# A change to a kernel

A Trainium2 kernel in Tile. Each change is traced through the code before it is run; then its result is given, and at the end why.

## The inputs

From the reference program:

~~~python
D_MODEL = 1024
BATCH = 1
SEQ = 256
DEPTH = 1
MIX_WIDTH = D_MODEL
RWKV_WIDTH = MIX_WIDTH // 2
POOL_WIDTH = MIX_WIDTH - RWKV_WIDTH
HEAD_SIZE = 64
N_HEADS = RWKV_WIDTH // HEAD_SIZE
D_DECAY_LORA = max(32, int(round(1.8 * RWKV_WIDTH ** 0.5 / 32)) * 32)
D_AAA_LORA = max(32, int(round(1.8 * RWKV_WIDTH ** 0.5 / 32)) * 32)
D_GATE_LORA = max(32, int(round(0.6 * RWKV_WIDTH ** 0.8 / 32)) * 32)
POOL_WINDOWS = (2, 4, 8, 16)
N_POOL_GROUPS = len(POOL_WINDOWS)
POOL_GROUP = POOL_WIDTH // N_POOL_GROUPS
D_FF = 256 * ((8 * D_MODEL // 3 + 255) // 256)
SPLIT_SIZES = (RWKV_WIDTH, RWKV_WIDTH, RWKV_WIDTH, D_DECAY_LORA, D_AAA_LORA, D_GATE_LORA, POOL_WIDTH)
RWKV_COLS = sum(SPLIT_SIZES[:6])
IN_COLS = sum(SPLIT_SIZES)
RMS_EPS = 1e-6
GN_EPS = 64e-5
L2_EPS = 1e-12
MIX_WIDTH_2 = D_MODEL
HEAD_DIM = 64
SWA_Q_HEADS = 8
SWA_KV_HEADS = 2
SWA_GROUP = SWA_Q_HEADS // SWA_KV_HEADS
WINDOW = 128
BLOCK = 128
DIFF_HEADS = 4
DIFF_VDIM = 2 * HEAD_DIM
Q_BLOCK = 128
def setup_inputs(seed=0):
    out = dict(first_inputs(seed))
    for name, value in second_inputs(seed + 1).items():
        if name != "x":
            out[name + "_2"] = value
    return out
def setup_inputs(seed=0):
    import zlib
    import numpy as np
    out = dict(_drawn_inputs(seed))
    spreads = {}
    factors = {'w_lora_up': 5.965,
     'a0': 3.165,
     'ln_b': 2.758,
     'g_mix_2': 3.094,
     'sinks_2': 8.0,
     'g_diff_2': 5.406,
     'g_cross_2': 8.0,
     'g_mem_2': 8.0,
     'g_mlp_2': 9.703,
     'g_final_2': 7.953}
    for name, (base, spread) in spreads.items():
        noise = np.random.default_rng([zlib.crc32(name.encode()), seed]).standard_normal(out[name].shape)
        drawn = base * np.exp(spread * noise) if base else spread * noise
        out[name] = __import__('jax').numpy.asarray(drawn.astype(out[name].dtype))
    for name, factor in factors.items():
        out[name] = (out[name] * factor).astype(out[name].dtype)
    return out
~~~

## The kernel

This version passes the check below. Parts that the changes do not touch are left out, as marked.

~~~python
import math
from contextlib import ExitStack
import concourse.bass as bass
import concourse.tile as tile
from concourse import mybir
from concourse._compat import with_exitstack
F32 = mybir.dt.float32
F32R = mybir.dt.float32r
BF16 = mybir.dt.bfloat16
I32 = mybir.dt.int32
AF = mybir.ActivationFunctionType
ALU = mybir.AluOpType
# ... lines 13 to 15 left out
P = 128
S = 256
D = 1024
KC = D // P
FF = 2816
FC = FF // P
FF2 = 4096
FC2 = FF2 // P
NPAIR = 4
CH = 64
NCH = S // CH
KAPPA = math.exp(-0.5)
# ... lines 28 to 33 stand in the diff
_o = 0
for _n in _VEC1024:
    PC[_n] = _o
    _o += 8
for _n in _VEC512:
    PC[_n] = _o
    _o += 4
for _n in ("mu_r", "mu_k", "mu_v"):
    PC[_n] = _o
    _o += 4
for _n, _w in (("mu_wa", 1), ("mu_g", 1), ("g_diff_2", 1), ("lams", 4), ("sinks", 8)):
    PC[_n] = _o
    _o += _w
NPC = _o
# ... lines 48 to 55 left out
for _n, _w in (("bd", 128), ("cen", 128), ("id2", 64), ("ms", 64), ("mi", 64), ("m16", 64), ("m32", 64), ("uu", 256), ("icnt", 64)):
    CR[_n] = (_o, _o + _w)
    _o += _w
NCR = _o
QC = {"wl": (0, 512), "al": (512, 1024), "gl": (1024, 1536), "wp": (1536, 2048)}
NQ = 2048
W_IN_COLS = (
# ... lines 63 to 69 stand in the diff
T_FFN_UP = tiles_of([(0, 8)], [(128 * i, 128 * i + 128) for i in range(FC)])
T_FFN_DN = tiles_of([(0, 8), (8, 8), (16, 6)], [(128 * i, 128 * i + 128) for i in range(8)])
T_WIN = tiles_of([(0, 8)], W_IN_COLS)
T_OUT = [(k0, 4, c, c + 256) for k0 in (4, 0) for c in range(0, 1024, 256)]
T_OUT2 = [(k0, 4, c, c + 256) for k0 in (0, 4) for c in range(0, 1024, 256)]
T_IN2 = (
# ... lines 76 to 83 left out
T_UP = tiles_of([(0, 8)], [(128 * i, 128 * i + 128) for i in range(FC2)])
T_DN = tiles_of([(8 * k, 8) for k in range(4)], [(128 * i, 128 * i + 128) for i in range(8)])
class Stream:
    def __init__(self, nc, pools, ap, tiles):
        self.nc, self.pools, self.ap, self.tiles = nc, pools, ap, list(tiles)
        self.at, self.off = 0, 0
    def next(self):
        nc = self.nc
        raw_pool, hi_pool, lo_pool = self.pools
        k0, nk, c0, c1 = self.tiles[self.at]
        self.at += 1
        w = c1 - c0
        n = nk * w
        raw = raw_pool.tile([P, WT], F32, tag="raw", name="raw")
        nc.sync.dma_start(raw[:, :n], self.ap[self.off : self.off + P * n].rearrange("(p n) -> p n", p=P))
        self.off += P * n
        hi = hi_pool.tile([P, WT], F32R, tag="hi", name="hi")
        lo = lo_pool.tile([P, WT], F32R, tag="lo", name="lo")
        nc.scalar.copy(hi[:, :n], raw[:, :n])
        nc.vector.tensor_tensor(lo[:, :n], raw[:, :n], hi[:, :n].bitcast(F32), op=ALU.subtract)
        view = lambda t: t[:, :n].rearrange("p (k c) -> p k c", k=nk)
        return k0, nk, view(hi), view(lo)
# ... lines 106 to 111 stand in the diff
    tmp = ctx.enter_context(tc.tile_pool(name="tmp", bufs=2))
    wraw = ctx.enter_context(tc.tile_pool(name="wraw", bufs=3))
    whi = ctx.enter_context(tc.tile_pool(name="whi", bufs=4))
    wlo = ctx.enter_context(tc.tile_pool(name="wlo", bufs=4))
    ps_mm = ctx.enter_context(tc.tile_pool(name="ps_mm", bufs=4, space=PSUM))
    ps_sm = ctx.enter_context(tc.tile_pool(name="ps_sm", bufs=4, space=PSUM))
    dram = ctx.enter_context(tc.tile_pool(name="dram", bufs=1, space=DRAM))
    wpools = (wraw, whi, wlo)
    def bank(pool=None, name="bank"):
        pool = pool or ps_sm
        return pool.tile([P, 512], F32, tag="b", name=name)
    def mmbank():
        return bank(ps_mm, "mmb")
    par = cons.tile([P, NPC], F32, name="par")
# ... lines 126 to 130 left out
    def pv(name, j=0, w=1):
        return par[:, PC[name] + j : PC[name] + j + w]
# ... lines 133 to 143 left out
    def lookup(name, *args, **kw):
        if table["set"] != name:
            load = A.preload_act_table_set(name).ins
            for u in table["users"]:
                tc.add_manual_dep(load, u.name, NOSYNC, reason="table set")
            table.update(set=name, load=load, users=[])
        ins = A.activation(*args, **kw).ins
        tc.add_manual_dep(ins, table["load"].name, NOSYNC, reason="table set")
        table["users"].append(ins)
    LNEXP = "natural_log_exp_and_others"
    SIGTANH = "sigmoid_and_others"
    SILU = "silu_and_others"
    def rsqrt(mean, eps, n=S, name="rs", pool=None):
        pool = pool or tmp
        l = tmp.tile([P, n], F32, tag="rs_l", name="rs_l", bufs=1)
        y = tmp.tile([P, n], F32, tag="rs_y", name="rs_y", bufs=1)
        lookup(LNEXP, l, mean, AF.Ln, bias=EPS[eps])
        lookup(LNEXP, y, l, AF.Exp, scale=-0.5)
        t = tmp.tile([P, n], F32, tag="rs_t", name="rs_t", bufs=1)
        V.scalar_tensor_tensor(t, mean, float(eps), y, op0=ALU.add, op1=ALU.mult)
        V.tensor_tensor(t, t, y, op=ALU.mult)
        V.tensor_scalar(t, t, -0.5, 1.5, op0=ALU.mult, op1=ALU.add)
        r = pool.tile([P, n], F32, tag=name, name=name, bufs=2 if name == "rs" else 1)
        V.tensor_tensor(r, t, y, op=ALU.mult)
        return r
    def split(dst, j, src, scale=None, eng_hi=None):
        hi, lo = dst[:, j, 0, :], dst[:, j, 1, :]
        if scale is None:
            A.copy(hi, src)
            V.tensor_tensor(lo, src, hi.bitcast(F32), op=ALU.subtract)
        else:
            A.mul(hi, src, scale)
            V.scalar_tensor_tensor(lo, src, scale, hi.bitcast(F32), op0=ALU.mult, op1=ALU.subtract)
    def new_act(name):
        return act.tile([P, KC, 2, S], F32R, tag="act", name=name)
    class SumSq:
        def __init__(self, n=KC):
            self.acc = tmp.tile([P, S], F32, tag="ss_acc", name="ss_acc")
            self.n, self.at = n, 0
# ... lines 183 to 189 stand in the diff
                    A.activation(self.last, src, AF.Square, scale=scale)
            else:
                dst = self.acc
                if self.at:
                    dst = tmp.tile([P, S], F32, tag="ss_sq", name="ss_sq")
                if scale is None:
                    G.tensor_tensor(dst, src, src, op=ALU.mult)
                else:
                    t = tmp.tile([P, S], F32, tag="ss_t", name="ss_t", bufs=1)
                    G.tensor_scalar(t, src, scale, None, op0=ALU.mult)
                    G.tensor_tensor(dst, t, t, op=ALU.mult)
                if self.at:
                    G.tensor_tensor(self.acc, self.acc, dst, op=ALU.add)
            self.at += 1
        def mean(self):
            b = bank()
            PE.matmul(b[:, :S], lhsT=cgv("ones"), rhs=self.acc, start=True, stop=False)
            PE.matmul(b[:, :S], lhsT=cgv("ones"), rhs=self.last, start=False, stop=True)
            return b[:, :S]
    def mm3(dst, hi, lo, x, k, first, last):
        xh, xl = x[:, k, 0, :], x[:, k, 1, :]
# ... lines 211 to 220 stand in the diff
        if xnew is not None:
            split(xnew, j, xj, gain)
        for s, g in ss:
            s.add(xj, g)
    xa = new_act("xa")
    sq0 = act.tile([P, KC, S], F32, tag="act", name="sq0")
    for j in range(KC):
        split(xa, j, xT[:, j, :], pv("ffn1_norm", j))
        G.tensor_tensor(sq0[:, j, :], xT[:, j, :], xT[:, j, :], op=ALU.mult)
# ... lines 230 to 234 left out
    def swiglu(x, norm, n_gate, n_up, n_dn, xnew, gain, ss, mid=None):
# ... lines 236 to 238 left out
        with tc.tile_pool(name="h", bufs=1) as hp, tc.tile_pool(name="ht", bufs=2) as ht:
            h = hp.tile([P, FC, 2, S], F32R, name="h")
            for f in range(FC):
# ... lines 242 to 245 left out
                if f == 0:
                    rstd = norm()
# ... lines 248 to 258 left out
            for j in range(KC):
                b = mmbank()
                for _ in range(3):
                    k0, nk, hi, lo = sd.next()
                    for k in range(nk):
                        mm3(b[:, :S], hi[:, k, :], lo[:, k, :], h, k0 + k, k0 + k == 0, k0 + k == FC - 1)
                residual(j, b[:, :S], 0.5, gain(j), xnew, [(s, g(j) if g else None) for s, g in ss])
    one1 = cons.tile([1, 1], F32, name="one1")
    G.memset(one1, 1.0)
    def per_token(rs, name):
        b = bank()
        for t in range(2):
            PE.matmul(b[:, t : t + 1], lhsT=rs[0:1, t * P : (t + 1) * P], rhs=one1, start=True, stop=True)
# ... lines 272 to 278 stand in the diff
                dst = banks[t]
                for k in range(nk):
                    xh, xl = (x[:, k0 + k, s, t * P : (t + 1) * P] for s in (0, 1))
                    f, l = k0 + k == 0, k0 + k == KC - 1
# ... lines 283 to 288 stand in the diff
        nonlocal mg
        mg = new_act("mg")
        with tc.tile_pool(name="memp", bufs=2) as mp:
            for j in range(KC):
                mt = mp.tile([P, S], F32, name="memT")
# ... lines 294 to 310 stand in the diff
    y = None
    xc = None
    kv_ctx = ExitStack()
    with ExitStack() as rs_ctx:
        rk = rs_ctx.enter_context(tc.tile_pool(name="rk", bufs=1))
        early = ExitStack()
        re_ = early.enter_context(tc.tile_pool(name="re", bufs=1))
        rt = early.enter_context(tc.tile_pool(name="rt", bufs=16))
        def big(name, pool=None):
            return (pool or rk).tile([P, NPAIR, S], F32, name=name)
        def t256(name, w=S):
            return rt.tile([P, w], F32, tag="t", name=name)
# ... lines 323 to 326 left out
        def crv(name):
            return cr[:, CR[name][0] : CR[name][1]]
        def qv(name):
            return qm[:, QC[name][0] : QC[name][1]]
        def hmm(dst, lhsT, rhs, first=True, last=True):
            for h in range(2):
                sl = slice(h * 64, h * 64 + 64)
                PE.matmul(dst[sl], lhsT=lhsT[sl], rhs=rhs[sl], start=first, stop=last, skip_group_check=True)
        st = Stream(nc, wpools, a["win"], T_WIN)
        def shift(ps, np_, mu, dst):
            p = t256("sh_p", S + 1)
            G.memset(p[:np_, 0:1], 0.0)
            V.tensor_tensor(p[:np_, 1:], ps, rstd[:np_], op=ALU.mult)
# ... lines 340 to 390 stand in the diff
            Di, Dv, De = t256("Di"), t256("Dv"), t256("De")
            v2 = lambda x: x.rearrange("p (t s) -> p t s", t=2)
            dm = t256("dm", NCH)
            lookup(LNEXP, v2(Di), cum[:, :, 0, :], AF.Exp, scale=-KAPPA)
            lookup(LNEXP, v2(Dv), cum[:, :, 0, :], AF.Exp, scale=KAPPA)
            lookup(LNEXP, v2(De), cum[:, :, 1, :], AF.Exp, scale=-KAPPA)
            lookup(
                LNEXP,
                dm.rearrange("p (t c) -> p t c", t=2),
                cum[:, :, 1, :].rearrange("p t (c s) -> p t c s", c=2)[:, :, :, 0],
                AF.Exp,
# ... lines 402 to 433 stand in the diff
                bvw = b.rearrange("p (c e t) -> p c e t", c=NCH, e=2)
                for c in range(NCH):
                    hmm(bvw[:, c], lhs[:, p, c * CH : (c + 1) * CH], aqc[:, :, c, :])
            for b, dA, dM in ((bb, AbT, MbT), (bk2, AkT, MkT)):
# ... lines 438 to 478 stand in the diff
        def rows(d, h):
            return d[:, h, 0 : CH * CH].rearrange("u (s t) -> s u t", t=CH)
        def blocks(d):
            fl = d.rearrange("u h n -> (u h n)")
            return bass.AP(fl.tensor, fl.offset, [[HS // 4, P], [CH, 16], [1, 16]])
        def units(tl):
            return tl.rearrange("p a (c t) -> p (a c) t", t=CH)
# ... lines 486 to 509 left out
        for i, src in enumerate((TU, GU)):
            dZ = dram.tile([NU, 2, HS], F32, name=f"dZ{i}")
            for h in range(2):
                G.dma_start(rows(dZ, h), zt[:64, None, 0:CH].to_broadcast((64, NU, CH)))
            A.dma_start(blocks(dZ), src)
            t_ = tgg[:, i]
            for h in range(2):
                A.dma_start(units(t_[h * 64 : (h + 1) * 64]), rows(dZ, h))
            TG.append(t_)
# ... lines 519 to 643 stand in the diff
    def rope_tables():
      with tc.tile_pool(name="rope", bufs=1) as rp:
        posi = rp.tile([P, S], I32, name="posi")
        A.dma_start(posi, a["pos"].partition_broadcast(P))
        ang = rp.tile([P, S], F32, name="ang")
        G.tensor_copy(ang, posi)
        G.tensor_scalar(ang, ang, cgv("invf"), None, op0=ALU.mult)
        n = rp.tile([P, S], F32, name="n")
        MAGIC = 12582912.0
        G.tensor_scalar(n, ang, 1.0 / (2 * PI), None, op0=ALU.mult)
        G.tensor_scalar(n, n, MAGIC, None, op0=ALU.add)
        G.tensor_scalar(n, n, MAGIC, None, op0=ALU.subtract)
# ... lines 656 to 668 left out
        G.tensor_tensor(ang, ang, t, op=ALU.add)
# ... lines 670 to 672 left out
    ss, ssg = SumSq(), SumSq()
# ... lines 674 to 678 left out
    with ExitStack() as at_ctx:
        ak = at_ctx.enter_context(tc.tile_pool(name="ak", bufs=1))
        at = at_ctx.enter_context(tc.tile_pool(name="at", bufs=2))
# ... lines 682 to 698 left out
        o2 = new_act("o2")
        st = Stream(nc, wpools, a["win2"], T_IN2)
        def rope(b, pool, name, bufs=None):
            t1 = at.tile([P, S], F32, tag="ro1", name="ro1")
# ... lines 703 to 720 left out
        V.tensor_tensor(mean2, ssg.mean(), r1, op=ALU.mult)
        V.tensor_tensor(mean2, mean2, r1, op=ALU.mult)
        r2 = rsqrt(mean2, 1e-5, name="rs_2", pool=ak)
        rho = ak.tile([P, S], F32, name="rho")
        V.tensor_tensor(rho, r1, r2, op=ALU.mult)
# ... lines 726 to 728 left out
        V.tensor_tensor(crs, cosT, rho, op=ALU.mult)
        srs = ak.tile([P, S], F32, name="srs")
        V.tensor_tensor(srs, sinT, rho, op=ALU.mult)
# ... lines 732 to 735 left out
        for c in range(2):
            bs = [mmbank(), mmbank()]
# ... lines 738 to 753 left out
        def exps(bs, negm):
            e = at.tile([P, 2, 384], F32, tag="e", name="e")
            den = at.tile([P, 2, 2], F32, tag="den", name="den")
            for h in range(2):
                for bl_ in range(2):
                    lookup(
                        LNEXP, e[:, h, BLK[bl_]], bs[h][:, BLK[bl_]], AF.Exp,
                        bias=negm[:, h, bl_ : bl_ + 1], scale=0.125, accum_out=den[:, h, bl_ : bl_ + 1],
# ... lines 762 to 771 left out
        def swa(g, q):
            bs = [scores(q, kaM, h, 0) for h in range(2)]
# ... lines 774 to 795 left out
        def diff(h, q, kM):
            bs = [scores(q, kM, c, 1) for c in range(2)]
# ... lines 798 to 817 left out
            b2 = bank()
            PE.matmul(b2[:, :S], lhsT=cgv("ones128"), rhs=sq, start=True, stop=True)
            rd = rsqrt(b2[:, :S], 1e-5)
            on = at.tile([P, S], F32, tag="on", name="on")
            V.scalar_tensor_tensor(on, bO[:, :S], gd, rd, op0=ALU.mult, op1=ALU.mult)
            split(o2, 4 + h, on)
        for g in range(4):
            if g < 3:
                b = mmbank()
                proj_tile(st, xd, b[:, :S])
                qa.append(rope(b, at, "qr", 3))
            swa(g, qa[g])
        for h in range(4):
            b = mmbank()
            proj_tile(st, xd, b[:, :S])
            kM = masked(rope(b, at, "kr"), "kdM", 2)
            b = mmbank()
            proj_tile(st, xd, b[:, :S])
# ... lines 836 to 842 stand in the diff
            qc = at.tile([P, 2, S], F32, tag="qc", name="qc")
            bq = [mmbank(), mmbank()]
            for i in range(2):
                proj_tile(st, xe, bq[i][:, :S])
            if h == 0:
                rstd = rsqrt(ss.mean(), 1e-5)
            for i in range(2):
                V.tensor_tensor(qc[:, i, :], bq[i][:, :S], rstd, op=ALU.mult)
            bS_ = bank()
# ... lines 852 to 874 left out
            for i in range(2):
                for mt in range(2):
                    PE.matmul(
                        bO[:, i * S : (i + 1) * S],
                        lhsT=Vm[:, mt, h * 256 + i * P : h * 256 + (i + 1) * P],
                        rhs=pT[:, mt, :],
                        start=mt == 0,
                        stop=mt == 1,
                    )
            for i in range(2):
# ... lines 885 to 891 stand in the diff
        st = Stream(nc, wpools, a["up"], T_UP)
        sd = Stream(nc, wpools, a["dn"], T_DN)
        ahead = []
        for f_ in range(2):
            ahead.append(mmbank())
            proj_tile(st, xf, ahead[f_][:, :S])
        rstd = rsqrt(ss.mean(), 1e-5)
# ... lines 899 to 910 left out
        ss = SumSq()
        for j in range(KC):
            b = mmbank()
            for _ in range(4):
                k0, nk, hi, lo = sd.next()
# ... lines 916 to 921 left out
        rstd = rsqrt(ss.mean(), 1e-5)
        for j in range(KC):
            (G if j in (1, 4, 6) else V).tensor_tensor(og[:, 1, j, :], og[:, 0, j, :], rstd, op=ALU.mult)
            if j in (3, 5, 7):
                js = slice({3: 0, 5: 4, 7: 6}[j], j + 1)
# ... lines 927 to 951 left out
    same = (p[:, None] // 64) == (p[None, :] // 64)
# ... lines 953 to 964 left out
    put(cr, CR, "icnt", np.tile(cnt.reshape(1, 64), (P, 1)))
    return cg, cb, cr
def _layout(i):
# ... lines 968 to 971 left out
    par = np.zeros((P, NPC), f)
# ... lines 973 to 1008 left out
    def pair(o1, o2):
# ... lines 1010 to 1044 left out
~~~

## The check

Each version is built for the chip and then run in the instruction-level simulator with its race detector on. The run must end, and the outputs must be finite and agree with the reference within bounds. A version can fail by a data race, a semaphore race, a deadlock, NaN or inf, wrong values, a read of memory that it has not written, or a refusal by the build. The simulator fills memory that was never written with NaN and refuses most reads of bytes that still belong to an earlier tile. Tile gives a tile its slot at its first write; tiles of one tag take their slots in the order in which the code first writes them, while other ready work may be reordered; a deadlock over slots is found when the kernel is built.

## Change 1, to the kernel above

~~~diff
--- before.py
+++ after.py
@@ -28,6 +28,7 @@
 LAM_INIT = 0.8 - 0.6 * math.exp(-0.3 * 0)
 PI = math.pi
 WT = 1024
+FILL = (64, 2, 4, 2, 1, 2, 3, 2, 2)
 _VEC1024 = ["ffn1_norm", "mix_norm", "ffn2_norm", "final_norm", "g_mix_2", "g_cross_2", "g_mem_2", "g_mlp_2", "g_final_2"]
 _VEC512 = ["a0", "k_k", "k_a", "r_k", "ln_w", "ln_b", "pool_scale"]
 PC = {}
@@ -63,7 +64,7 @@
     [(1536, 1600), (1600, 1696)]
     + [(512, 640), (0, 128), (1024, 1152), (640, 768), (128, 256), (1152, 1280)]
     + [(768, 896), (256, 384), (1280, 1408), (896, 1024), (384, 512), (1408, 1536)]
-    + [(1696 + 128 * i, 1824 + 128 * i) for i in range(4)]
+    + [(1696 + 128 * i, 1824 + 128 * i) for i in (3, 2, 1, 0)]
 )
 def tiles_of(kc, cols):
     return [(k0, nk, c0, c1) for c0, c1 in cols for k0, nk in kc]
@@ -106,6 +107,7 @@
 @with_exitstack
 def tile_kernel(ctx: ExitStack, tc: tile.TileContext, a, out: bass.AP, dump=None):
     nc = tc.nc
+    ctx.enter_context(tc.manual_schedule(engines={mybir.EngineType.PE}))
     V, A, G, PE = nc.vector, nc.scalar, nc.gpsimd, nc.tensor
     cons = ctx.enter_context(tc.tile_pool(name="cons", bufs=1))
     act = ctx.enter_context(tc.tile_pool(name="act", bufs=3))
@@ -183,7 +185,7 @@
         def add(self, src, scale=None):
             last = self.at == self.n - 1
             if last:
-                self.last = tmp.tile([P, S], F32, tag="ss_last", name="ss_last", bufs=1)
+                self.last = tmp.tile([P, S], F32, tag="ss_last", name="ss_last")
                 if scale is None:
                     A.activation(self.last, src, AF.Square)
                 else:
@@ -211,10 +213,26 @@
         PE.matmul(dst, lhsT=hi, rhs=xh, start=first, stop=False, skip_group_check=True)
         PE.matmul(dst, lhsT=hi, rhs=xl, start=False, stop=False, skip_group_check=True)
         PE.matmul(dst, lhsT=lo, rhs=xh, start=False, stop=last, skip_group_check=True)
-    def proj_tile(st, x, dst, m=P):
+    def g_proj(st, x, dst, m=P):
         k0, nk, hi, lo = st.next()
         for k in range(nk):
             mm3(dst, hi[:, k, :m], lo[:, k, :m], x, k0 + k, k0 + k == 0, k0 + k == KC - 1)
+            yield
+    def proj_tile(st, x, dst, m=P):
+        for _ in g_proj(st, x, dst, m):
+            pass
+    class Filler:
+        def __init__(self, *gens):
+            self.gens = list(gens)
+        def __call__(self, n):
+            while n > 0 and self.gens:
+                try:
+                    next(self.gens[0])
+                    n -= 1
+                except StopIteration:
+                    self.gens.pop(0)
+        def drain(self):
+            self(1 << 30)
     def residual(j, ps, scale, gain, xnew, ss, ssgain=None):
         xj = xT[:, j, :]
         V.scalar_tensor_tensor(xj, ps, float(scale), xj, op0=ALU.mult, op1=ALU.add)
@@ -272,7 +290,7 @@
         r = tmp.tile([P, 2], F32, tag=name, name=name, bufs=1)
         V.tensor_copy(r, b[:, :2])
         return r
-    def proj_n(st, x, banks, ntile):
+    def g_proj_n(st, x, banks, ntile):
         for i in range(ntile):
             k0, nk, hi, lo = st.next()
             for t in range(2):
@@ -283,6 +301,10 @@
                     PE.matmul(dst, lhsT=xh, rhs=hi[:, k, :], start=f, stop=False, skip_group_check=True)
                     PE.matmul(dst, lhsT=xl, rhs=hi[:, k, :], start=False, stop=False, skip_group_check=True)
                     PE.matmul(dst, lhsT=xh, rhs=lo[:, k, :], start=False, stop=l, skip_group_check=True)
+                    yield
+    def proj_n(st, x, banks, ntile):
+        for _ in g_proj_n(st, x, banks, ntile):
+            pass
     mg = None
     memss = SumSq()
     def memory_operand():
@@ -294,17 +316,35 @@
                 A.dma_start(mt, a["mem"][:, j, :])
                 split(mg, j, mt, pv("g_mem_2", j))
                 memss.add(mt)
-    def memory_kv(rm, rmN, KmT, Vm):
+    def g_memory_kv(rm, rmN, KmT, Vm):
         st = Stream(nc, wpools, a["ckv"], T_CKV)
         for j in range(KC):
             b = mmbank()
-            proj_tile(st, mg, b[:, :S])
+            yield from g_proj(st, mg, b[:, :S])
             V.tensor_tensor(KmT[:, j, :], b[:, :S], rm, op=ALU.mult)
         for j in range(4):
             bs = [mmbank(), mmbank()]
-            proj_n(st, mg, [b[:, :S] for b in bs], 2)
+            yield from g_proj_n(st, mg, [b[:, :S] for b in bs], 2)
             for t in range(2):
                 A.mul(Vm[:, t, j * 256 : (j + 1) * 256], bs[t][:, :S], rmN[:, t : t + 1])
+    def g_out_first(st, src, banks):
+        for q in range(4):
+            k0, nk, hi, lo = st.next()
+            for jj in range(2):
+                for k in range(nk):
+                    js = slice(jj * P, (jj + 1) * P)
+                    mm3(banks[q][:, jj * S : (jj + 1) * S], hi[:, k, js], lo[:, k, js], src, k0 + k, jj == 0 and k == 0, False)
+                    yield
+    def out_second(st, src, banks, scale, gain, xnew, ss):
+        for q in range(4):
+            k0, nk, hi, lo = st.next()
+            for jj in range(2):
+                for k in range(nk):
+                    js = slice(jj * P, (jj + 1) * P)
+                    mm3(banks[q][:, jj * S : (jj + 1) * S], hi[:, k, js], lo[:, k, js], src, k0 + k, False, k == nk - 1)
+            for jj in range(2):
+                j = 2 * q + jj
+                residual(j, banks[q][:, jj * S : (jj + 1) * S], scale, gain(j), xnew, [(s, None) for s in ss])
     xb = new_act("xb")
     ss = SumSq()
     swiglu(xa, first_rstd, "g1", "u1", "d1", xb, lambda j: pv("mix_norm", j), [(ss, None)], mid=memory_operand)
@@ -340,51 +380,32 @@
             d = t256("sh_d")
             G.tensor_tensor(d[:np_], p[:np_, :S], p[:np_, 1:], op=ALU.subtract)
             V.scalar_tensor_tensor(dst, d[:np_], mu, p[:np_, 1:], op0=ALU.mult, op1=ALU.add)
-        bwa, bgl = mmbank(), mmbank()
-        proj_tile(st, xb, bwa[:64, :S], 64)
-        proj_tile(st, xb, bgl[:96, :S], 96)
-        rstd = rsqrt(ss.mean(), 1e-6)
-        rm = rsqrt(memss.mean(), 1e-5, name="rs_m", pool=rk)
-        rmN = per_token(rm, "rmN")
-        pwa = re_.tile([P, S], F32, name="pwa")
-        shift(bwa[:64, :S], 64, par[:64, PC["mu_wa"] : PC["mu_wa"] + 1], pwa[:64])
-        pgl = re_.tile([P, S], F32, name="pgl")
-        shift(bgl[:96, :S], 96, par[:96, PC["mu_g"] : PC["mu_g"] + 1], pgl[:96])
-        tw = re_.tile([P, S], F32, name="tw")
-        G.memset(tw[32:33], 1.0)
-        lookup(SIGTANH, tw[:32], pwa[:32], AF.Tanh)
-        sgl = re_.tile([P, S], F32, name="sgl")
-        lookup(SIGTANH, sgl[:96], pgl[:96], AF.Sigmoid)
-        sig = re_.tile([P, 2, 512], F32, name="sig")
-        for t in range(2):
-            bz = bank()
-            PE.matmul(bz, lhsT=tw[:33, t * P : (t + 1) * P], rhs=qv("wl")[:33], start=True, stop=True)
-            lookup(SIGTANH, sig[:, t, :], bz, AF.Sigmoid)
+        def c4(ap):
+            return ap.rearrange("p (c t) -> p c t", c=NCH)
+        def bc(m, n=NCH):
+            return m[:, None, :].to_broadcast((P, n, m.shape[1]))
         aq = [rk.tile([P, 2, S], F32, name=f"aq{p}") for p in range(NPAIR)]
         bh, kh, vT = big("bh", re_), big("kh", re_), big("vT", re_)
         gl, gb = big("gl"), big("gb")
         f = rk.tile([P, NPAIR, NCH], F32, name="f")
         Vn, Bn, Kn = big("Vn"), big("Bn"), big("Kn")
         AbT, AkT, MbT, MkT = big("AbT"), big("AkT"), big("MbT"), big("MkT")
-        for p in range(NPAIR):
+        pwa = re_.tile([P, S], F32, name="pwa")
+        pgl = re_.tile([P, S], F32, name="pgl")
+        tw = re_.tile([P, S], F32, name="tw")
+        G.memset(tw[32:33], 1.0)
+        sgl = re_.tile([P, S], F32, name="sgl")
+        sig = re_.tile([P, 2, 512], F32, name="sig")
+        pair = [{} for _ in range(NPAIR)]
+        def proj_one(nm, p):
+            b = mmbank()
+            proj_tile(st, xb, b[:, :S])
+            dst = vT[:, p, :] if nm == "mu_v" else t256(nm)
+            pair[p][nm] = dst
+            return lambda: shift(b[:, :S], P, pv(nm, p), dst)
+        def cum_part(p):
+            bcum = bank()
             cs = slice(p * P, (p + 1) * P)
-            ba = bank()
-            PE.matmul(ba[:, :S], lhsT=qv("al")[32:64, cs], rhs=pwa[32:64], start=True, stop=True)
-            PE.matmul(ba[:, S:], lhsT=qv("gl")[:96, cs], rhs=sgl[:96], start=True, stop=True)
-            lookup(SIGTANH, bh[:, p, :], ba[:, :S], AF.Sigmoid, bias=pv("a0", p))
-            V.tensor_copy(gl[:, p, :], ba[:, S:])
-        def c4(ap):
-            return ap.rearrange("p (c t) -> p c t", c=NCH)
-        def bc(m, n=NCH):
-            return m[:, None, :].to_broadcast((P, n, m.shape[1]))
-        for p in range(NPAIR):
-            cs = slice(p * P, (p + 1) * P)
-            bk, br, bv = mmbank(), mmbank(), mmbank()
-            kp, rp_, vp = t256("kp"), t256("rp"), vT[:, p, :]
-            for b, nm, dst in ((bk, "mu_k", kp), (br, "mu_r", rp_), (bv, "mu_v", vp)):
-                proj_tile(st, xb, b[:, :S])
-                shift(b[:, :S], P, pv(nm, p), dst)
-            bcum = bank()
             for t in range(2):
                 PE.matmul(bcum[:, t * 256 : (t + 1) * 256], lhsT=sig[:, t, cs], rhs=crv("uu"), start=True, stop=True)
             cum = bcum.rearrange("p (t e s) -> p t e s", t=2, e=2)
@@ -402,32 +423,41 @@
                 scale=KAPPA,
             )
             V.tensor_tensor(f[:, p, 0 : NCH - 1], c4(Di)[:, 0 : NCH - 1, CH - 1], dm[:, 1:NCH], op=ALU.mult)
+            pair[p].update(Di=Di, Dv=Dv, De=De)
+        def key_part(p):
+            q = pair[p]
+            kp = q["mu_k"]
             sq = t256("sq")
             A.activation(sq, kp, AF.Square, scale=pv("k_k", p))
             bs = bank()
+            q["bs"] = bs
             PE.matmul(bs[:, :S], lhsT=crv("bd"), rhs=sq, start=True, stop=True)
             ms = t256("ms")
             V.tensor_scalar(ms, bs[:, :S], 1e-24 / 64, None, op0=ALU.max)
             rn = rsqrt(ms, 0.0)
             kk = t256("kk")
             V.scalar_tensor_tensor(kk, kp, pv("k_k", p), rn, op0=ALU.mult, op1=ALU.mult)
-            V.scalar_tensor_tensor(aq[p][:, 0, :], kk, -0.125, De, op0=ALU.mult, op1=ALU.mult)
-            V.tensor_tensor(aq[p][:, 1, :], rp_, Di, op=ALU.mult)
+            V.scalar_tensor_tensor(aq[p][:, 0, :], kk, -0.125, q["De"], op0=ALU.mult, op1=ALU.mult)
             t1 = t256("t1")
             V.scalar_tensor_tensor(t1, kk, 0.125, bh[:, p, :], op0=ALU.mult, op1=ALU.mult)
             t2 = t256("t2")
             V.tensor_scalar(t2, bh[:, p, :], -1.0, pv("k_a", p), op0=ALU.add, op1=ALU.mult)
-            G.tensor_tensor(bh[:, p, :], t1, Dv, op=ALU.mult)
+            G.tensor_tensor(bh[:, p, :], t1, q["Dv"], op=ALU.mult)
             kf = t256("kf")
             V.scalar_tensor_tensor(kf, t2, 1.0, kp, op0=ALU.add, op1=ALU.mult)
-            G.tensor_tensor(kh[:, p, :], kf, Dv, op=ALU.mult)
+            G.tensor_tensor(kh[:, p, :], kf, q["Dv"], op=ALU.mult)
+            V.tensor_tensor(aq[p][:, 1, :], q["mu_r"], q["Di"], op=ALU.mult)
             t3 = t256("t3")
-            V.scalar_tensor_tensor(t3, rp_, pv("r_k", p), kf, op0=ALU.mult, op1=ALU.mult)
-            PE.matmul(bs[:, S:], lhsT=crv("bd"), rhs=t3, start=True, stop=True)
+            V.scalar_tensor_tensor(t3, q["mu_r"], pv("r_k", p), kf, op0=ALU.mult, op1=ALU.mult)
+            q["t3"] = t3
+        def bonus_part(p):
+            bs = pair[p]["bs"]
+            PE.matmul(bs[:, S:], lhsT=crv("bd"), rhs=pair[p]["t3"], start=True, stop=True)
             t4 = t256("t4")
-            V.scalar_tensor_tensor(t4, bs[:, S:], 64.0, vp, op0=ALU.mult, op1=ALU.mult)
+            V.scalar_tensor_tensor(t4, bs[:, S:], 64.0, vT[:, p, :], op0=ALU.mult, op1=ALU.mult)
             V.scalar_tensor_tensor(gb[:, p, :], t4, pv("ln_b", p), gl[:, p, :], op0=ALU.add, op1=ALU.mult)
             G.tensor_scalar(gl[:, p, :], gl[:, p, :], pv("ln_w", p), None, op0=ALU.mult)
+        def score_part(p):
             bb, bk2 = bank(), bank()
             aqc = aq[p].rearrange("p e (c t) -> p e c t", c=NCH)
             for lhs, b in ((bh, bb), (kh, bk2)):
@@ -438,41 +468,100 @@
                 bvw = b.rearrange("p (c e t) -> p c e t", c=NCH, e=2)
                 V.tensor_tensor(c4(dA[:, p, :]), bvw[:, :, 0, :], bc(crv("ms")), op=ALU.mult)
                 V.tensor_tensor(c4(dM[:, p, :]), bvw[:, :, 1, :], bc(crv("mi")), op=ALU.mult)
+        def form_part(p):
             bn1, bn2 = bank(), bank()
-            for src, b, o in ((bh, bn1, 0), (kh, bn1, S), (vT, bn2, 0)):
+            for src, b, o in ((vT, bn2, 0), (bh, bn1, 0), (kh, bn1, S)):
                 for c in range(NCH):
                     hmm(b[:, o + c * CH : o + (c + 1) * CH], src[:, p, c * CH : (c + 1) * CH], crv("id2"))
+            A.copy(Vn[:, p, :], bn2[:, :S])
             A.copy(Bn[:, p, :], bn1[:, :S])
             A.copy(Kn[:, p, :], bn1[:, S:])
-            A.copy(Vn[:, p, :], bn2[:, :S])
-        y = new_act("y")
-        for g_ in range(4):
-            b = mmbank()
-            proj_tile(st, xb, b[:, :S])
-            win = 2 << g_
-            pp = t256("pp")
-            V.tensor_tensor(pp, b[:, :S], rstd, op=ALU.mult)
-            cur = pp
-            sh = 1
-            while sh < win:
-                nx = t256("pw")
-                G.tensor_copy(nx[:, :sh], cur[:, :sh])
-                G.tensor_tensor(nx[:, sh:], cur[:, sh:], cur[:, : S - sh], op=ALU.add)
-                cur = nx
-                sh *= 2
-            po = t256("po")
-            V.scalar_tensor_tensor(po, cur, 1.0 / win, pp, op0=ALU.mult, op1=ALU.subtract)
-            V.tensor_tensor(po[:, :16], cur[:, :16], crv("icnt")[:, g_ * 16 : (g_ + 1) * 16], op=ALU.mult)
-            V.tensor_tensor(po[:, :16], po[:, :16], pp[:, :16], op=ALU.subtract)
-            bm = bank()
-            PE.matmul(bm[:, :S], lhsT=qv("wp")[:, g_ * P : (g_ + 1) * P], rhs=po, start=True, stop=True)
-            split(y, 4 + g_, bm[:, :S], pv("pool_scale", g_))
+        bwa, bgl = mmbank(), mmbank()
+        proj_tile(st, xb, bwa[:64, :S], 64)
+        proj_tile(st, xb, bgl[:96, :S], 96)
+        rstd = rsqrt(ss.mean(), 1e-6)
+        shift(bwa[:64, :S], 64, par[:64, PC["mu_wa"] : PC["mu_wa"] + 1], pwa[:64])
+        shift(bgl[:96, :S], 96, par[:96, PC["mu_g"] : PC["mu_g"] + 1], pgl[:96])
+        rm = rsqrt(memss.mean(), 1e-5, name="rs_m", pool=rk)
+        lookup(SIGTANH, tw[:32], pwa[:32], AF.Tanh)
+        lookup(SIGTANH, sgl[:96], pgl[:96], AF.Sigmoid)
+        proj_one("mu_k", 0)()
+        proj_one("mu_r", 0)()
+        for t in range(2):
+            bz = bank()
+            PE.matmul(bz, lhsT=tw[:33, t * P : (t + 1) * P], rhs=qv("wl")[:33], start=True, stop=True)
+            lookup(SIGTANH, sig[:, t, :], bz, AF.Sigmoid)
+        for p in range(NPAIR):
+            cs = slice(p * P, (p + 1) * P)
+            ba = bank()
+            PE.matmul(ba[:, :S], lhsT=qv("al")[32:64, cs], rhs=pwa[32:64], start=True, stop=True)
+            PE.matmul(ba[:, S:], lhsT=qv("gl")[:96, cs], rhs=sgl[:96], start=True, stop=True)
+            lookup(SIGTANH, bh[:, p, :], ba[:, :S], AF.Sigmoid, bias=pv("a0", p))
+            V.tensor_copy(gl[:, p, :], ba[:, S:])
+        rmN = per_token(rm, "rmN")
+        proj_one("mu_v", 0)()
+        cum_part(0)
+        for p in range(NPAIR):
+            if p + 1 < NPAIR:
+                proj_one("mu_k", p + 1)()
+                key_part(p)
+                proj_one("mu_r", p + 1)()
+                cum_part(p + 1)
+                proj_one("mu_v", p + 1)()
+                bonus_part(p)
+                score_part(p)
+                form_part(p)
+            else:
+                y = new_act("y")
+                pooled = {}
+                def pool_proj(g_):
+                    b = mmbank()
+                    proj_tile(st, xb, b[:, :S])
+                    win = 2 << g_
+                    pp = t256("pp")
+                    V.tensor_tensor(pp, b[:, :S], rstd, op=ALU.mult)
+                    cur = pp
+                    sh = 1
+                    while sh < win:
+                        nx = t256("pw")
+                        G.tensor_copy(nx[:, :sh], cur[:, :sh])
+                        G.tensor_tensor(nx[:, sh:], cur[:, sh:], cur[:, : S - sh], op=ALU.add)
+                        cur = nx
+                        sh *= 2
+                    po = t256("po")
+                    V.scalar_tensor_tensor(po, cur, 1.0 / win, pp, op0=ALU.mult, op1=ALU.subtract)
+                    V.tensor_tensor(po[:, :16], cur[:, :16], crv("icnt")[:, g_ * 16 : (g_ + 1) * 16], op=ALU.mult)
+                    V.tensor_tensor(po[:, :16], po[:, :16], pp[:, :16], op=ALU.subtract)
+                    pooled[g_] = po
+                def pool_mix(g_):
+                    bm = bank()
+                    PE.matmul(bm[:, :S], lhsT=qv("wp")[:, g_ * P : (g_ + 1) * P], rhs=pooled[g_], start=True, stop=True)
+                    split(y, 4 + g_, bm[:, :S], pv("pool_scale", g_))
+                pool_proj(3)
+                key_part(p)
+                pool_proj(2)
+                pool_proj(1)
+                pool_mix(3)
+                bonus_part(p)
+                score_part(p)
+                pool_proj(0)
+                form_part(p)
+                pool_mix(2)
+                pool_mix(1)
+                pool_mix(0)
         early.close()
         kvp = kv_ctx.enter_context(tc.tile_pool(name="kvp", bufs=1, side="right"))
         KmT = kvp.tile([P, KC, S], F32, name="KmT")
         Vm = kvp.tile([P, 2, D], F32, name="Vm")
+        rl = rs_ctx.enter_context(tc.tile_pool(name="rl", bufs=1))
         rt = rs_ctx.enter_context(tc.tile_pool(name="rt2", bufs=10))
-        r2k = rs_ctx.enter_context(tc.tile_pool(name="r2k", bufs=4))
+        r2k = rs_ctx.enter_context(tc.tile_pool(name="r2k", bufs=6))
+        st_out = Stream(nc, wpools, a["wout"], T_OUT)
+        banks_out = []
+        def g_wout():
+            banks_out.extend(mmbank() for _ in range(4))
+            yield from g_out_first(st_out, y, banks_out)
+        fill = Filler(g_memory_kv(rm, rmN, KmT, Vm), g_wout())
         tgg = act.tile([P, 3, NPAIR, S], F32, tag="act", name="tgg")
         HS = CH * CH + CH
         NU = NPAIR * NCH
@@ -519,125 +608,142 @@
         T16, G16 = TG
         G64 = tgg[:, 2]
         HB = NPAIR * S // 2
-        for q in range(2):
-            ps_ = slice(2 * q, 2 * q + 2)
-            def bank8():
-                b = bank()
-                return b, b.rearrange("p (n t) -> p n t", t=CH)
-            def flat2(tl):
-                return tl.rearrange("p a b -> p (a b)") if len(tl.shape) == 3 else tl
-            def n8(tl):
-                return flat2(tl).rearrange("p (n t) -> p n t", t=CH)
-            Tc, Gc = flat2(T16[:, ps_, :]), flat2(G16[:, ps_, :])
-            Ab2 = flat2(AbT[:, ps_, :])
-            for lv, mname in enumerate(("m16", "m32")):
-                Y_ = r2k.tile([P, HB], F32, tag="t", name="lvY")
-                G.tensor_tensor(n8(Y_), n8(Ab2), bc(crv(mname), 8), op=ALU.mult)
-                b1, b1v = bank8()
-                for n in range(8):
-                    hmm(b1v[:, n], n8(Y_)[:, n], n8(Tc)[:, n])
-                P1 = r2k.tile([P, HB], F32, tag="t", name="lvP")
-                A.copy(P1, b1)
-                b2, b2v = bank8()
-                for n in range(8):
-                    hmm(b2v[:, n], n8(P1)[:, n], n8(Gc)[:, n])
-                if lv == 0:
-                    b3, b3v = bank8()
-                    for n in range(8):
-                        hmm(b3v[:, n], n8(Gc)[:, n], n8(P1)[:, n])
-                    Tn, Gn = r2k.tile([P, HB], F32, tag="t", name="lvT"), r2k.tile([P, HB], F32, tag="t", name="lvG")
-                    V.tensor_tensor(Gn, b2, Gc, op=ALU.add)
-                    V.tensor_tensor(Tn, b3, Tc, op=ALU.add)
-                    Tc, Gc = Tn, Gn
-                else:
-                    V.tensor_tensor(flat2(G64[:, ps_, :]), b2, Gc, op=ALU.add)
+        halves = [slice(0, 2), slice(2, 4)]
+        def flat(tl):
+            return tl.rearrange("p a b -> p (a b)") if len(tl.shape) == 3 else tl
+        def n8(tl):
+            return flat(tl).rearrange("p (n t) -> p n t", t=CH)
+        def products(lhsT, rhs):
+            b = bank()
+            bv = b.rearrange("p (n t) -> p n t", t=CH)
+            for n in range(8):
+                hmm(bv[:, n], n8(lhsT)[:, n], n8(rhs)[:, n])
+            return b
+        def half(name):
+            return r2k.tile([P, HB], F32, tag="t", name=name)
+        Y16 = rl.tile([P, NPAIR, S], F32, name="Y16")
+        for q in halves:
+            G.tensor_tensor(n8(Y16[:, q, :]), n8(AbT[:, q, :]), bc(crv("m16"), 8), op=ALU.mult)
+        for q in halves:
+            G.tensor_tensor(n8(AbT[:, q, :]), n8(AbT[:, q, :]), bc(crv("m32"), 8), op=ALU.mult)
+        fill(FILL[0])
+        P1 = []
+        for q in halves:
+            b = products(Y16[:, q, :], T16[:, q, :])
+            P1.append(half("P1"))
+            A.copy(P1[-1], b)
+        fill(FILL[1])
+        T32, G32 = [], []
+        for i, q in enumerate(halves):
+            b = products(P1[i], G16[:, q, :])
+            G32.append(half("G32"))
+            V.tensor_tensor(G32[i], b, flat(G16[:, q, :]), op=ALU.add)
+            b = products(G16[:, q, :], P1[i])
+            T32.append(half("T32"))
+            V.tensor_tensor(T32[i], b, flat(T16[:, q, :]), op=ALU.add)
+        fill(FILL[2])
+        P2 = []
+        for i, q in enumerate(halves):
+            b = products(AbT[:, q, :], T32[i])
+            P2.append(half("P2"))
+            A.copy(P2[-1], b)
+        fill(FILL[3])
+        for i, q in enumerate(halves):
+            b = products(P2[i], G32[i])
+            V.tensor_tensor(flat(G64[:, q, :]), b, G32[i], op=ALU.add)
+        def half_bank():
+            b = bank()
+            return b, b[:, :S].rearrange("p (n t) -> p n t", t=CH)
+        def t4(name):
+            return t256(name).rearrange("p (n t) -> p n t", t=CH)
+        def norm_one(c, bY):
+            yc = t256("yc")
+            A.copy(yc, bY[:, :S])
+            def centre():
+                b2 = bank()
+                PE.matmul(b2[:, :S], lhsT=crv("cen"), rhs=yc, start=True, stop=True)
+                ysq = t256("ysq")
+                A.activation(ysq, b2[:, :S], AF.Square)
+                def variance():
+                    b3 = bank()
+                    PE.matmul(b3[:, :S], lhsT=crv("bd"), rhs=ysq, start=True, stop=True)
+                    rg = rsqrt(b3[:, :S], 64e-5)
+                    cc = slice(c * CH, (c + 1) * CH)
+                    yn = t256("yn")
+                    V.tensor_tensor(yn, b2[:, :S], rg, op=ALU.mult)
+                    ynv = yn.rearrange("p (n t) -> p n t", t=CH)
+                    V.tensor_tensor(ynv, ynv, gl[:, :, cc], op=ALU.mult)
+                    V.tensor_tensor(ynv, ynv, gb[:, :, cc], op=ALU.add)
+                    A.copy(y[:, 0:4, 0, cc], ynv)
+                    V.tensor_tensor(y[:, 0:4, 1, cc], ynv, y[:, 0:4, 0, cc].bitcast(F32), op=ALU.subtract)
+                return variance
+            return centre
+        def scores_of_values(c):
+            b, bR = half_bank()
+            cc = slice(c * CH, (c + 1) * CH)
+            for p in range(NPAIR):
+                hmm(bR[:, p], AkT[:, p, cc], Vn[:, p, cc], p == 0, c == 0)
+            return bR
+        bR = scores_of_values(0)
         Sst = None
+        centre = None
         for c in range(NCH):
             cc = slice(c * CH, (c + 1) * CH)
-            p4 = lambda b: b[:, :S].rearrange("p (n t) -> p n t", t=CH)
-            b = bank()
-            bR = p4(b)
+            more = c < NCH - 1
+            if Sst is not None:
+                for p in range(NPAIR):
+                    hmm(bR[:, p], aq[p][:, 0, cc], Sst[:, p, :], False, True)
+            R = t4("R")
+            V.tensor_copy(R, bR)
+            bYf, bY = half_bank()
             for p in range(NPAIR):
-                hmm(bR[:, p], AkT[:, p, cc], Vn[:, p, cc], True, Sst is None)
+                hmm(bY[:, p], Vn[:, p, cc], MkT[:, p, cc], p == 0, False)
                 if Sst is not None:
-                    hmm(bR[:, p], aq[p][:, 0, cc], Sst[:, p, :], False, True)
-            R = t256("R").rearrange("p (n t) -> p n t", t=CH)
-            V.tensor_copy(R, bR)
-            b = bank()
-            bSA = p4(b)
+                    hmm(bY[:, p], Sst[:, p, :], aq[p][:, 1, cc], False, False)
+            fill(FILL[4])
+            _, bSA = half_bank()
             for p in range(NPAIR):
                 hmm(bSA[:, p], G64[:, p, cc], R[:, p])
-            SA = t256("SA").rearrange("p (n t) -> p n t", t=CH)
+            SA = t4("SA")
             V.tensor_copy(SA, bSA)
-            Snew = None
-            if c < NCH - 1:
-                b = bank()
-                bS = p4(b)
+            variance = centre() if centre else None
+            if more:
+                fb = f[:, :, c][:, :, None].to_broadcast((P, NPAIR, CH))
+                if Sst is not None:
+                    Sf = t4("Sf")
+                    G.tensor_tensor(Sf, Sst, fb, op=ALU.mult)
+                _, bS = half_bank()
                 for p in range(NPAIR):
-                    hmm(bS[:, p], Kn[:, p, cc], Vn[:, p, cc], True, False)
+                    hmm(bS[:, p], Kn[:, p, cc], Vn[:, p, cc], p == 0, False)
+            fill(FILL[5])
+            if more:
+                for p in range(NPAIR):
                     hmm(bS[:, p], Bn[:, p, cc], SA[:, p], False, True)
-                Snew = t256("Sst").rearrange("p (n t) -> p n t", t=CH)
-                fb = f[:, :, c][:, :, None].to_broadcast((P, NPAIR, CH))
+                Snew = t4("Sst")
                 V.tensor_tensor(Snew, bS, fb, op=ALU.mult)
                 if Sst is not None:
-                    Sf = t256("Sf").rearrange("p (n t) -> p n t", t=CH)
-                    G.tensor_tensor(Sf, Sst, fb, op=ALU.mult)
                     V.tensor_tensor(Snew, Snew, Sf, op=ALU.add)
-            b = bank()
-            bY = p4(b)
             for p in range(NPAIR):
-                hmm(bY[:, p], Vn[:, p, cc], MkT[:, p, cc], True, False)
-                if Sst is not None:
-                    hmm(bY[:, p], Sst[:, p, :], aq[p][:, 1, cc], False, False)
                 hmm(bY[:, p], SA[:, p], MbT[:, p, cc], False, True)
-            Sst = Snew
-            yc = t256("yc")
-            A.copy(yc, b[:, :S])
-            b2 = bank()
-            PE.matmul(b2[:, :S], lhsT=crv("cen"), rhs=yc, start=True, stop=True)
-            ysq = t256("ysq")
-            A.activation(ysq, b2[:, :S], AF.Square)
-            b3 = bank()
-            PE.matmul(b3[:, :S], lhsT=crv("bd"), rhs=ysq, start=True, stop=True)
-            rg = rsqrt(b3[:, :S], 64e-5)
-            yn = t256("yn")
-            V.tensor_tensor(yn, b2[:, :S], rg, op=ALU.mult)
-            ynv = yn.rearrange("p (n t) -> p n t", t=CH)
-            V.tensor_tensor(ynv, ynv, gl[:, :, cc], op=ALU.mult)
-            V.tensor_tensor(ynv, ynv, gb[:, :, cc], op=ALU.add)
-            A.copy(y[:, 0:4, 0, cc], ynv)
-            V.tensor_tensor(y[:, 0:4, 1, cc], ynv, y[:, 0:4, 0, cc].bitcast(F32), op=ALU.subtract)
+            centre = norm_one(c, bYf)
+            if variance:
+                variance()
+            if more:
+                bR = scores_of_values(c + 1)
+                Sst = Snew
+            fill(FILL[6])
+        fill(FILL[7])
+        variance = centre()
+        fill(FILL[8])
+        variance()
+        fill.drain()
         if dump:
             for nm, t_ in (("gl", gl), ("gb", gb), ("AbT", AbT), ("T16", T16), ("G16", G16), ("G64", G64), ("kh", kh), ("bh", bh), ("vT", vT), ("Vn", Vn)):
                 if nm in dump:
                     nc.sync.dma_start(dump[nm], t_)
-        memory_kv(rm, rmN, KmT, Vm)
-    def out_proj(name, tiles, src, scale, gain, xnew, ss):
-        st = Stream(nc, wpools, a[name], tiles)
-        banks = [mmbank() for _ in range(4)]
-        order = []
-        for half in range(2):
-            for q in range(4):
-                k0, nk, hi, lo = st.next()
-                for jj in range(2):
-                    dst = banks[q][:, jj * S : (jj + 1) * S]
-                    for k in range(nk):
-                        mm3(
-                            dst,
-                            hi[:, k, jj * P : (jj + 1) * P],
-                            lo[:, k, jj * P : (jj + 1) * P],
-                            src,
-                            k0 + k,
-                            half == 0 and jj == 0 and k == 0,
-                            half == 1 and k == nk - 1,
-                        )
-                if half == 1:
-                    for jj in range(2):
-                        j = 2 * q + jj
-                        residual(j, banks[q][:, jj * S : (jj + 1) * S], scale, gain(j), xnew, [(s, None) for s in ss])
     xc = new_act("xc")
     ss = SumSq()
-    out_proj("wout", T_OUT, y, 1.0, lambda j: pv("ffn2_norm", j), xc, [ss])
+    out_second(st_out, y, banks_out, 1.0, lambda j: pv("ffn2_norm", j), xc, [ss])
     ssc = ss
     cosT = kvp.tile([P, S], F32, name="cosT")
     sinT = kvp.tile([P, S], F32, name="sinT")
@@ -836,7 +942,10 @@
             diff(h, rope(b, at, "qr", 3), kM)
         xe = new_act("xe")
         ss = SumSq()
-        out_proj("wout2", T_OUT2, o2, 1.0, lambda j: pv("g_cross_2", j), xe, [ss])
+        st = Stream(nc, wpools, a["wout2"], T_OUT2)
+        banks = [mmbank() for _ in range(4)]
+        Filler(g_out_first(st, o2, banks)).drain()
+        out_second(st, o2, banks, 1.0, lambda j: pv("g_cross_2", j), xe, [ss])
         o3 = new_act("o3")
         st = Stream(nc, wpools, a["cq"], T_CQ)
         for h in range(4):
@@ -885,7 +994,10 @@
                 split(o3, 2 * h + i, bO[:, i * S : (i + 1) * S])
         xf = new_act("xf")
         ss = SumSq()
-        out_proj("co", T_OUT2, o3, 1.0, lambda j: pv("g_mlp_2", j), xf, [ss])
+        st = Stream(nc, wpools, a["co"], T_OUT2)
+        banks = [mmbank() for _ in range(4)]
+        Filler(g_out_first(st, o3, banks)).drain()
+        out_second(st, o3, banks, 1.0, lambda j: pv("g_mlp_2", j), xf, [ss])
     kv_ctx.close()
     with tc.tile_pool(name="h2", bufs=1) as hp, tc.tile_pool(name="ht", bufs=2) as ht:
         h = hp.tile([P, FC2, 2, S], F32R, name="h2")
~~~

### Trace

1. The hunks, in diff order.
 - `FILL`: nine counts for a filler.
 - `W_IN_COLS`: the four pool column groups now come as 3, 2, 1, 0.
 - `manual_schedule` for PE.
 - `ss_last`: one slot becomes two.
 - `g_proj`, `g_proj_n`, `g_memory_kv`, `g_out_first`: generators over `whi`/`wlo` and `ps_mm`; with them the plain function `out_second` and the class `Filler`.
 - The per-pair work is cut into parts that share `rt` (16 slots) and `ps_sm` (4 banks).
 - New pool `rl` holds `Y16`; `r2k` goes from 4 to 6 slots; `AbT` is masked in place.
 - The chunk loop is pipelined, with start flags on `p == 0` only.
 - The three output projections are rewritten.

2. Does the weight order match its use? After the two narrow tiles, the columns are 512 (k0), 0 (r0), 1024 (v0), then k1, r1, v1, and so on. The calls are k0, r0, v0; for p=0 k1, r1, v1; for p=2 k3, r3, v3; then `pool_proj(3)`, `(2)`, `(1)`, `(0)`. This matches the reversed groups. The host packing is left out; the kernel stream takes `T_WIN`, built from the same list.

3. PE now runs in written order. Does any slot wait on later PE work? `memss` writes its `ss_last` during the first FFN, `ss` writes its own at the end, and both are then read, `ss.mean()` first. With one slot, the second write would wait for `memss.mean()`, which now stands behind `ss.mean()` on PE, a cycle. `bufs=2` holds both. `ss_acc` has two slots already. Later, `ss` and `ssg` also fit two.

4. Does `rs` (two slots) clog? `rstd` lives until `pool_proj(0)`; each `rn` dies at `kk`. Two at most. `rm` has its own tag `rs_m`.

5. `rt`, 16 slots. Worst point, `key_part(p)` with k(p+1) projected: mu_k, mu_r, Di, Dv, De, the next mu_k, sq, ms, kk, t1, t2, kf, t3 make 13. At p=3, `po` of group 3 replaces the next mu_k, again 13. After that, t3 and at most four `po` remain, plus pp and two rolling windows. The written order never needs 17.

6. `ps_sm` in the pair loop. `bs` lives from `key_part` to `bonus_part`; between them stands one `bcum`, or `bm` for p=3. `score_part` and `form_part` take two each after `bs` is read. Does the start=True into `bs[:, S:]` harm `bs[:, :S]`? The Trainium skill's PSUM page says first_mm clears bits, not data, and nothing accumulates there afterwards. Closed.

7. `act`, three slots. At pooling `mg`, `xb`, `y` are live. `tgg` needs `xb` gone, and its last reader `pool_proj(0)` is earlier on PE. Then `mg`, `y`, `tgg` stay until the fillers end. `xc` is first written in `out_second`, after `fill.drain()`, so `mg`'s slot is free by then.

8. `ps_mm`, four banks. The K part of `g_memory_kv` uses one bank per column group and the V part two. `g_wout` takes four, only after the first generator has ended. A suspended generator keeps its bank, but no other user of `ps_mm` stands between the fills. The `raw`, `hi` and `lo` tiles likewise have one stream at a time. With k0=4 first in `T_OUT`, `g_out_first` reads `y[:, 4..7]`, written by `pool_mix`; `out_second` reads `y[:, 0..3]` after the last `variance()`. An early start of `g_wout` would therefore also be legal.

9. After 64 yields the filler may stop just before the last K evacuation. The next call runs it, and `drain` guarantees the end of all of them before `KmT` and `Vm` are used. Closed.

10. Triangular levels. Old level 0: P1 = Y16·T, G += P1·G, T += G·P1; level 1 uses m32, the new T and the new G. New: `products(Y16, T16)`, `products(P1, G16)`, `products(G16, P1)`, `products(AbT, T32)`, `products(P2, G32)`. Same operands in the same places. `AbT` is overwritten by the m32 product only after the m16 product has read both halves, and Tile tracks that access. Earlier readers in left-out lines stand before it in program order. The printed later code reads `AbT` only for a dump.

11. `r2k`: P1a, P1b, G32a, T32a, G32b, T32b fill six. P2a takes the slot of P1a, whose last reader is the product for T32a, earlier on PE. P2b takes that of P1b. No cycle.

12. Flags in the chunk loop. The half-open sums now overlap in one bank: for `bR` at c=1, four value products are written, then four state products are added. Does a later start clear an earlier sum? Start is True only for p=0, once for each `h`. The outputs are partitions 0-63 and 64-127, separate quadrant pairs. On p=1..3 the bits are clear, so the first product overwrites and the second adds: the first idiom of the Trainium skill's PSUM page, with disjoint columns. `bY` and `bS` follow it. `g_out_first` starts only at `jj == 0 and k == 0`, and `out_second` never.

13. Chunk values. c=0: `Sst` is None, so R is the value part with stop True, and Snew = bS·f. c=1: `Sst` is added to `bR` and `bY` with chunk 1's columns; Sf = Sst·f reads the old state; Snew = bS·f + Sf. The old code has the same formula. c=3: no bS, and no new `bR`. The norm of chunk 0 is centred in trip 1 and finished there; `variance` holds its own `c`, so the column slice stays right. Chunk 3 ends after the loop.

14. Banks in trip c=1: bR is freed by R; bY stays; bSA is freed by SA; `centre()` takes b2; bS makes three held. After Snew and yc, bS and bY go; `variance()` adds b3, then the new bR comes. Peak is four even with bSA counted. `rt2`, ten slots: Sst, R, SA, Sf, Snew, previous yc, ysq, yn, new yc make nine at most. Closed.

15. Does an operand break an engine rule? GpSimd works on `Y16`, `AbT`, `Sf`, all SBUF. PSUM is read by VectorE or ScalarE, one PSUM input each (`V.tensor_tensor(Snew, bS, fb)`; `yn` from `b2` and `rg` in SBUF). Closed.

16. Space. Growth: `ss_last` 1024 bytes throughout; `Y16` 4096 and `r2k` 4096 after `early.close()`. In the early phase stand `re_` with 20480 printed bytes and `rt` with at least 16448. In the later phase stand `rl` 4096, `rt2` 10240, `r2k` 12288, `kvp` 18432, so 45056. If `qm` (8192) lies in the early pool, the early phase has at least 45120, about equal, so the later phase sets no markedly new peak. Which pool holds `qm`, and the size of the constants, are left out, so the total cannot be formed; this is the open risk.

17. Weighing. No fault is found. The riskiest new accesses are the half-open accumulations sharing one bank, closed by `p == 0` as the start flag, and the PE order with `memss`, closed by the second `ss_last` slot. What remains is the unseen space total and unseen parts under the fixed PE order. The forecast is a pass.

Verdict before the run: it passes the check (chance of passing: 83 in 100).

### Result

The version passed the check.

## Why change 1 passed

A near version deadlocked:

~~~text
DeadlockException: Deadlock detected!
Tile ss_last_2498 (needed by I-2499, InstActivation from kernel.py::190) is waiting for a slot of tag 'ss_last' (without tag= or offset=, a tile's tag is its name) of pool 'tmp' (bufs=1); all of that tag's slots are held by ss_last_1772.
Tile hi_2870 (needed by I-2872, InstTensorCopy from kernel.py::103) is waiting for a slot of tag 'hi' (without tag= or offset=, a tile's tag is its name) of pool 'whi' (bufs=4); all of that tag's slots are held by hi_2645, hi_2683, hi_2752, hi_2802.
[cut]
~~~

From that version to this one:

~~~diff
--- before.py
+++ after.py
@@ -65,5 +65,5 @@
     + [(512, 640), (0, 128), (1024, 1152), (640, 768), (128, 256), (1152, 1280)]
     + [(768, 896), (256, 384), (1280, 1408), (896, 1024), (384, 512), (1408, 1536)]
-    + [(1696 + 128 * i, 1824 + 128 * i) for i in range(4)]
+    + [(1696 + 128 * i, 1824 + 128 * i) for i in (3, 2, 1, 0)]
 )
 def tiles_of(kc, cols):
@@ -186,5 +186,5 @@
             last = self.at == self.n - 1
             if last:
-                self.last = tmp.tile([P, S], F32, tag="ss_last", name="ss_last", bufs=1)
+                self.last = tmp.tile([P, S], F32, tag="ss_last", name="ss_last")
                 if scale is None:
                     A.activation(self.last, src, AF.Square)
~~~

The easiest place to break is the slot of tag `ss_last`. `manual_schedule` fixes PE in written order. `memss` fills its `ss_last` during the first FFN through `mid=memory_operand`, and `ss` fills another at the end of that FFN. PE reaches `rstd = rsqrt(ss.mean(), 1e-6)` before `rm = rsqrt(memss.mean(), ...)`.

With `bufs=1`, the write for `ss` needs the slot that `memss` holds. That slot is released only by `memss.mean()`, which PE cannot reach before `ss.mean()`. The message shows this wait: ss_last_2498 waits, and ss_last_1772 holds the only slot. That these are `ss` and `memss` is likely, since the message does not name the readers. The four held `hi` tiles are likely a consequence, their PE readers being stuck behind the same matmul.

Dropping `bufs=1` gives the tag two slots from `tmp`, so both squares stand together. The other hunk, in `W_IN_COLS`, only reorders four column groups of equal width, so it changes no tile count or slot. The kernel before the change had one slot and the same order of calls, but left PE free to run `memss.mean()` early.

The deciding rule comes from the task's statement about slots, the printed code and the message: a slot is reused only after its readers, and these stand in a fixed PE order. The near version yields no program, so nothing reaches a chip.

The trace in hindsight. The forecast was right, and step 3 decided it: it names the cycle with one slot and the cure with two, before the message.

Step 10 is false in "The printed later code reads `AbT` only for a dump": `products(AbT[:, q, :], T32[i])` reads it too, as meant, in masked form. The result stands. Step 1 is too broad in "with start flags on `p == 0` only": the products into `bSA` start on every `p`, which is harmless because each is complete in one matmul. The recount of step 5 gives 13 tiles, and then at most three live `po`, since `pool_mix(3)` precedes `pool_proj(0)`; its bound of four is loose. The sums of steps 14 and 16 (nine tiles, 20480, 45056, 45120) recount the same.

Steps 2, 3 (for `ssg`) and 16 rested partly on left-out lines. The pass settles the open space total, and that the unseen parts build under the fixed PE order.

To carry over. When an engine's order is fixed by `manual_schedule`, list each one-slot tag written by two objects before either is read, and compare the write order with the order of the reads on that engine.
